# A change to a kernel

A Trainium2 kernel in raw Bass. Each change is traced through the code before it is run; then its result is given, and at the end why.

## The inputs

From the reference program:

~~~python
D_MODEL = 1024
BATCH = 1
SEQ = 128
DEPTH = 2
DEC_BATCH = 1
DEC_SEQ = 256
PAST_LEN = 128
GRID_W = 64
N_Q_HEADS = 8
N_KV_HEADS = 2
GQA_GROUP = N_Q_HEADS // N_KV_HEADS
HEAD_DIM = 64
AXIS_DIM = HEAD_DIM // 2
ATTN_WIDTH = N_Q_HEADS * HEAD_DIM
KV_WIDTH = N_KV_HEADS * HEAD_DIM
ROPE_THETA = 10000.0
Q_BLOCK = 128
HGRN_HEADS = 4
HGRN_K = 128
HGRN_V = 128
HGRN_WIDTH = HGRN_HEADS * HGRN_K
HGRN_CHUNK = 64
N_EXPERTS = 16
N_GROUPS = 4
EXPERTS_PER_GROUP = N_EXPERTS // N_GROUPS
TOP_K = 2
D_FF = 512
EPS = 1e-6
IN_WIDTHS = (ATTN_WIDTH, KV_WIDTH, KV_WIDTH, HGRN_WIDTH, HGRN_WIDTH, HGRN_WIDTH, HGRN_WIDTH, HGRN_WIDTH, D_MODEL, D_MODEL)
IN_COLS = ATTN_WIDTH + 2 * KV_WIDTH + 5 * HGRN_WIDTH + 2 * D_MODEL
kernel_name = 'hybrid_gqa_hgrn2_moe_diffusion_step'
F32 = jnp.float32
_drawn_inputs = setup_inputs
def setup_inputs(seed: int = 0) -> dict:
    key = jax.random.key(seed)
    ks = jax.random.split(key, 32)
    def nrm(k, shape, scale=1.0):
        return jax.random.normal(k, shape, F32) * scale
    return {
        'x_prompt': nrm(ks[0], (BATCH, SEQ, D_MODEL)),
        'x_sample': nrm(ks[1], (DEC_BATCH, DEC_SEQ, D_MODEL)),
        'cache_k': nrm(ks[2], (DEC_BATCH, DEPTH, N_KV_HEADS, PAST_LEN, HEAD_DIM)),
        'cache_v': nrm(ks[3], (DEC_BATCH, DEPTH, N_KV_HEADS, PAST_LEN, HEAD_DIM)),
        'state_fwd': nrm(ks[4], (DEC_BATCH, DEPTH, HGRN_HEADS, HGRN_K, HGRN_V), 0.5),
        'state_bwd': nrm(ks[5], (DEC_BATCH, DEPTH, HGRN_HEADS, HGRN_K, HGRN_V), 0.5),
        'c': nrm(ks[6], (DEC_BATCH, D_MODEL)),
        'c_ctx': nrm(ks[7], (D_MODEL,)),
        'norm1_w': 1.0 + nrm(ks[8], (DEPTH, D_MODEL), 0.02),
        'norm2_w': 1.0 + nrm(ks[9], (DEPTH, D_MODEL), 0.02),
        'w_mod': nrm(ks[10], (DEPTH, D_MODEL, 6 * D_MODEL), 0.5 * D_MODEL ** -0.5),
        'b_mod': nrm(ks[11], (DEPTH, 6 * D_MODEL), 0.02),
        'w_in': nrm(ks[12], (DEPTH, D_MODEL, IN_COLS), D_MODEL ** -0.5),
        'q_norm_w': 1.0 + nrm(ks[13], (DEPTH, HEAD_DIM), 0.02),
        'k_norm_w': 1.0 + nrm(ks[14], (DEPTH, HEAD_DIM), 0.02),
        'hgrn_lb_fwd': 1.0 + nrm(ks[15], (DEPTH, HGRN_WIDTH), 0.1),
        'hgrn_lb_bwd': 1.0 + nrm(ks[16], (DEPTH, HGRN_WIDTH), 0.1),
        'hgrn_norm_w': 1.0 + nrm(ks[17], (DEPTH, HGRN_V), 0.02),
        'w_br_attn': nrm(ks[18], (DEPTH, ATTN_WIDTH, D_MODEL), ATTN_WIDTH ** -0.5),
        'w_br_hgrn': nrm(ks[19], (DEPTH, HGRN_WIDTH, D_MODEL), HGRN_WIDTH ** -0.5),
        'w_out': nrm(ks[20], (DEPTH, D_MODEL, D_MODEL), D_MODEL ** -0.5),
        'w_router': nrm(ks[21], (D_MODEL, N_EXPERTS), D_MODEL ** -0.5),
        'b_router': nrm(ks[22], (N_EXPERTS,), 0.01),
        'w_exp_gate': nrm(ks[23], (DEPTH, N_EXPERTS, D_MODEL, D_FF), D_MODEL ** -0.5),
        'w_exp_up': nrm(ks[24], (DEPTH, N_EXPERTS, D_MODEL, D_FF), D_MODEL ** -0.5),
        'w_exp_down': nrm(ks[25], (DEPTH, N_EXPERTS, D_FF, D_MODEL), D_FF ** -0.5),
    }
def setup_inputs(seed=0):
    import zlib
    import numpy as np
    out = dict(_drawn_inputs(seed))
    spreads = {}
    factors = {'cache_k': 3.142,
     'state_fwd': 8.0,
     'state_bwd': 8.0,
     'norm1_w': 2.798,
     'q_norm_w': 8.0,
     'k_norm_w': 2.86,
     'hgrn_norm_w': 4.239}
    for name, (base, spread) in spreads.items():
        noise = np.random.default_rng([zlib.crc32(name.encode()), seed]).standard_normal(out[name].shape)
        drawn = base * np.exp(spread * noise) if base else spread * noise
        out[name] = __import__('jax').numpy.asarray(drawn.astype(out[name].dtype))
    for name, factor in factors.items():
        out[name] = (out[name] * factor).astype(out[name].dtype)
    return out
~~~

## The kernel

This version passes the check below. Parts that the changes do not touch are left out, as marked.

~~~python
from contextlib import ExitStack
import numpy as np
import concourse.bass as bass
from concourse import mybir
F32 = mybir.dt.float32
I32 = mybir.dt.int32
U8 = mybir.dt.uint8
ALU = mybir.AluOpType
ACT = mybir.ActivationFunctionType
AX = mybir.AxisListType
P = 128
D = 1024
KC = D // P
NT = 3
TOK = NT * P
DEPTH = 2
NQ, NKV, HD = 8, 2, 64
HH, HK = 4, 128
SEG = HH * NT
NE, NG, EPG = 16, 4, 4
FF = 512
BLK = 64
# ... lines 23 to 26 left out
YROWS = (NE + MAX_EXTRA) * BLK
FAR = 10000.0
NGATH = NE + 1
# ... lines 30 to 39 stand in the diff
MIX_SLOTS = 4
NU = [len(u) for u in MIX_UNITS]
UNIT_NO = [{u: n for n, u in enumerate(units)} for units in MIX_UNITS]
LAST_GROUP = {"q": NT - 1, "kv": NT - 1, "hq": HH - 1, "ff": HH - 1, "fb": HH - 1, "i": NT - 1, "g": NT - 1,
              "wba": KC - 1, "wbh": KC - 1}
def last_group(unit):
    kind, i = unit
    if kind == "mod":
        return unit
    if kind in ("ga", "gh"):
        return kind, 4 * i + 3
    return kind, NT * (i + 1) - 1 if kind == "wo" else LAST_GROUP[kind]
SLOT_LOADS = [[len([n for n in range(NU[L]) if n % MIX_SLOTS == s]) if s < MIX_SLOTS else 0 for s in range(6)]
              for L in range(DEPTH)]
FIRST_EXPERTS = [(4, 5, 3, 0, 1, 2)] + [(3, 0, 1, 2, 4, 5)] * (DEPTH - 1)
COL0 = {("q", 0): 0, ("kv", 0): 512, ("hq", 0): 768, ("ff", 0): 1280, ("fb", 0): 1792, ("i", 0): 2304,
        ("g", 0): 2816, ("ga", 0): 3328, ("ga", 1): 3840, ("gh", 0): 4352, ("gh", 1): 4864}
def mod_groups(first, last):
# ... lines 58 to 66 stand in the diff
GROUPS += [[g for g in GROUPS[0] if g[0] not in ("mod", "ms")]] * (DEPTH - 1)
ALL_GROUPS = [(L, g) for L in range(DEPTH) for g in GROUPS[L]]
GROUP_NO = {lg: n for n, lg in enumerate(ALL_GROUPS)}
ATT_STEPS = 4 * NT
ATT_AT = {g: k for k, g in enumerate([("hq", 3)] + [("ff", h) for h in range(HH)] + [("fb", h) for h in range(HH)]
# ... lines 72 to 78 stand in the diff
Y0 = 16 * (MAX_EXTRA * BLK // P) // 3
C_ID, C_TRI, C_ONE, C_IOTA, C_E64, C_OB, C_BEFORE, C_COS, C_SIN, C_SEL = 0, 128, 256, 384, 448, 464, 480, 496, 624, 752
NCONST = 784
def shape_constants():
# ... lines 83 to 90 left out
    for cnd in range(2):
        c[16 * cnd::32, C_SEL + 16 * cnd:C_SEL + 16 * (cnd + 1)] = 1.0
# ... lines 93 to 110 left out
def build(nc, a, o):
    y_prompt, y_sample, new_k, new_v, new_sf, new_sb = o
    mod_scr = nc.dram_tensor("mod_scr", [DEPTH, 2, 6 * D], F32, kind="Internal").ap()
    y_scr = nc.dram_tensor("y_scr", [YROWS, D], F32, kind="Internal").ap()
    with ExitStack() as ctx:
        def sb(name, shape, dt=F32):
# ... lines 117 to 121 left out
        hrow = sb("hrow", [P, NT, D])
        hT = sb("hT", [P, KC, TOK])
        modb = sb("modb", [P, 3, 2, D])
        nw = sb("nw", [P, D])
        gen = sb("gen", [P, 9240])
# ... lines 127 to 149 left out
        iota = const[:, C_IOTA:C_IOTA + BLK]
        S = ring[:, 4:6, :].rearrange("p a b -> p (a b)")
# ... lines 152 to 180 left out
        def g(n):
            off[0] += n
            assert off[0] <= 9240 - D
            return gen[:, off[0] - n:off[0]]
        Pm = g(NT * BLK).rearrange("p (t s) -> p t s", t=NT)
# ... lines 186 to 197 left out
        posm = g(NT * NPOS).rearrange("p (t e) -> p t e", t=NT)
        rlog = g(TOK)
        sc, sel, rank, top, oh0, oh1, selm, pos, t48, idxa = [g(NT * NE) for _ in range(10)]
        cmp1, cmp2 = g(192), g(192)
# ... lines 202 to 207 stand in the diff
        pS = ctx.enter_context(nc.psum_tensor("pS", [P, 2, 512], F32))
        pX = [ctx.enter_context(nc.psum_tensor(f"pX{i}", [P, 512], F32)) for i in range(4)]
        bank = [pG[0][:, :], pG[1][:, :], pS[:, 0, :], pS[:, 1, :]] + [x[:, :] for x in pX]
# ... lines 211 to 221 left out
        nw_in = sem("nw_in")
        ctx_in = sem("ctx_in")
        mod_stored = [sem("mod_stored0"), sem("mod_stored1")]
# ... lines 225 to 228 left out
        mods_in = sem("mods_in")
# ... lines 230 to 233 left out
        h_ready = sem("h_ready")
# ... lines 235 to 296 left out
        route_ready = sem("route_ready")
        e_P = sem("e_P")
        e_gather = sem("e_gather")
        e_xrow = sem("e_xrow")
        e_xTp = sem("e_xTp")
        e_xT = sem("e_xT")
# ... lines 303 to 316 left out
        yg_in = [sem(f"yg_in{t}") for t in range(NT)]
        x_done = sem("x_done")
        dve_own = sem("dve_own")
        pool_own = sem("pool_own")
        e_own = sem("e_own")
# ... lines 322 to 352 left out
        def mods_stored(m):
            return 32 * (m - MOD_FIRST) // 2
# ... lines 355 to 357 left out
        def _(sp):
            sp.dma_start(prow[0:8, :], a["c_ctx"].rearrange("(k c) -> k c", k=8)).then_inc(setup_in, 16)
            sp.dma_start(prow[8:16, :], a["c"].rearrange("b (k c) -> (b k) c", k=8)).then_inc(setup_in, 16)
# ... lines 361 to 363 left out
            sp.dma_start(const[:, :], a["consts"]).then_inc(setup_in, 16)
            ov = sp.alloc_register("sp_further")
            sp.reg_mov(ov, 0)
            def unit(L, name):
                s = UNIT_NO[L][name] % MIX_SLOTS
                kind, i = name
                dst = ring[:, s, :].rearrange("p (k n) -> p k n", k=KC)
# ... lines 371 to 373 left out
                elif kind == "wba" or kind == "wbh":
                    dst = ring[:, s, :].rearrange("p (k n) -> p k n", k=4)
                    src = a["w_br_attn" if kind == "wba" else "w_br_hgrn"][L].rearrange("(k p) n -> p k n", p=P)
                elif kind == "wo":
                    src = a["w_out"][L].rearrange("(k p) n -> p k n", p=P)[:, :, 512 * i:512 * (i + 1)]
                else:
                    width = 256 if kind == "kv" else 512
                    c0 = COL0[name]
                    dst = dst[:, :, 0:width]
                    src = a["w_in"][L].rearrange("(k p) n -> p k n", p=P)[:, :, c0:c0 + width]
                sp.dma_start(dst, src).then_inc(landed[s], 16)
            def expert(L, e, s0, part):
                if part < 2:
                    src = a[("w_exp_gate", "w_exp_up")[part]][L, e, :, :].rearrange("(k p) n -> p k n", p=P)
                    dst = ring[:, s0 + part, :].rearrange("p (k n) -> p k n", k=KC)
                else:
                    src = a["w_exp_down"][L, e, :, :].rearrange("(k p) n -> p k n", p=P)
                    dst = ring[:, s0 + part, :].rearrange("p (k n) -> p k n", k=4)
                return sp.dma_start(dst, src).then_inc(landed[s0 + part], 16)
            def further_done(e):
                sp.reg_add(ov, ov, sp.value_load(nov[0:1, bass.ds(e, 1)], min_val=0, max_val=5))
                sp.wait_ge(v_pe, sp.snap(ov) * 5 + 1)
            for L in range(DEPTH):
                for n, name in enumerate(MIX_UNITS[L]):
                    if n >= MIX_SLOTS:
                        sp.wait_ge(group, gno(L, last_group(MIX_UNITS[L][n - MIX_SLOTS])) + 1)
                    elif L > 0:
# ... lines 401 to 406 stand in the diff
                    unit(L, name)
                for slot in FIRST_EXPERTS[L]:
                    if slot < MIX_SLOTS:
                        last = max(n for n in range(NU[L]) if n % MIX_SLOTS == slot)
                        sp.wait_ge(group, gno(L, last_group(MIX_UNITS[L][last])) + 1)
                    elif slot == MIX_SLOTS:
                        sp.wait_ge(x_mid, 2 * NT * (L + 1))
                        if L == 0:
                            for s in (*e_ydma, v_dma):
                                sp.wait_ge(s, Y0)
                    expert(L, slot // 3, 3 * (slot // 3), slot % 3)
                sp.wait_ge(route_ready, L + 1)
                with sp.Fori(1, NE // 2) as p:
                    for j in range(2):
                        sp.wait_ge(e_up, p * 2 + (L * NE + j - 1))
# ... lines 422 to 424 left out
                        sp.wait_ge(e_down, p * 2 + (L * NE + j - 1))
                        expert(L, p * 2 + j, 3 * j, 2)
            sp.wait_ge(x_done, NT * (DEPTH - 1) + 1)
            sp.dma_start(y_prompt[0], xs[:, 0, :]).then_inc(out_done, 16)
            for t in range(1, NT):
                sp.wait_ge(x_done, NT * (DEPTH - 1) + t + 1)
                sp.dma_start(y_sample[0, (t - 1) * P:t * P, :], xs[:, t, :]).then_inc(out_done, 16)
            sp.wait_ge(out_done, 16 * NT)
            sp.wait_ge(st_stored, 16 * 2 * DEPTH)
            sp.wait_ge(kv_stored, 16 * 2 * DEPTH)
        @block.gpsimd
        def _(pool):
            own = [0]
            def link(ins):
                own[0] += 1
                ins.then_inc(pool_own, 1)
                pool.wait_ge(pool_own, own[0])
            def load_norm(L, which):
                src = a[("norm1_w", "norm2_w")[which]][L:L + 1, :]
                pool.dma_start(nw[:, :], src.broadcast_to([P, D])).then_inc(nw_in, 16)
            def load_mod(L, v, dst, s):
                for cnd in range(2):
                    src = mod_scr[L, cnd:cnd + 1, v * D:(v + 1) * D]
                    pool.dma_start(modb[:, dst, cnd, :], src.broadcast_to([P, D])).then_inc(s, 16)
            def mean_root(s, n, stat0, width, done):
                pool.wait_ge(s, n)
                return pool.tensor_tensor(stat[:, stat0:stat0 + width], stat[:, stat0:stat0 + width],
                                          half[:, 0:width], ALU.pow).then_inc(done, 1)
            pool.wait_ge(zeroed, 1)
            for L in range(DEPTH):
                pool.dma_start(brow[0:6 * D // P, L, :], a["b_mod"][L].rearrange("(r c) -> r c", c=P)).then_inc(layer_in, 16)
            load_norm(0, 0)
            pool.dma_start(xs[:, 0, :], a["x_prompt"][0]).then_inc(x_in, 16)
            pool.dma_start(xs[:, 1:3, :], a["x_sample"][0].rearrange("(t p) c -> p t c", p=P)).then_inc(x_in, 16)
            for n, (dst, name, w) in enumerate(((qnw, "q_norm_w", HD), (knw, "k_norm_w", HD), (hnw, "hgrn_norm_w", HK))):
                for L in range(DEPTH):
                    pool.dma_start(dst[:, L, :], a[name][L:L + 1, :].broadcast_to([P, w])).then_inc(small_in, 16)
            pool.dma_start(wr[:, :, :], a["w_router"].rearrange("(k p) e -> p k e", p=P)).then_inc(small_in, 16)
# ... lines 463 to 475 stand in the diff
                for u in range(2):
# ... lines 477 to 479 left out
                for d, n in enumerate(("state_fwd", "state_bwd")):
                    pool.dma_start(St[:, d, :, :], a[n][0, L].rearrange("h k v -> k h v")).then_inc(ctx_in, 16)
                load_norm(L, 1)
                for n in range(2 * NT):
# ... lines 484 to 492 left out
                    last = pool.tensor_tensor(x, x, bc(w, [P, heads, HD], 1), ALU.mult)
                    if t > 0:
# ... lines 495 to 502 left out
                        for b in range(2):
                            last = pool.tensor_tensor(B5[:, :, :, b, :], x5[:, :, :, 1 - b, :],
                                                      bc(sin[:, :, b, :], [P, heads, 2, 16], 1), ALU.mult)
                        link(last)
                        last = pool.tensor_tensor(x, A, B, ALU.add)
# ... lines 508 to 528 left out
                for d, dst in ((0, E[0]), (1, W[0])):
# ... lines 530 to 532 left out
                    pool.tensor_tensor(dst.rearrange("p (s t) -> p s t", s=SEG), end, Cs[d][:, :, 1 - d:129 - d],
# ... lines 534 to 536 left out
                for b in range(2):
                    pool.wait_ge(mod_stored[b], mods_stored(MOD_LATE if L == 0 else DEPTH * MODS))
                load_mod(L, 2, 2, gate_in)
# ... lines 540 to 542 left out
                load_mod(L, 3, 0, mods_in)
                load_mod(L, 4, 1, mods_in)
# ... lines 545 to 555 stand in the diff
        def _(act):
            def sync_group(L, name):
# ... lines 558 to 562 left out
            for i, r in enumerate(range(NE * BLK, YROWS, P)):
                act.dma_start(y_scr[r:r + P, :].rearrange("p (a c) -> p a c", a=4),
# ... lines 565 to 572 left out
            def mod_copy(m):
                ps = sync_group(0, ("mod", m))
                if 2 <= m < MOD_FIRST + 2:
                    act.wait_ge(mod_bc, min(m - 1, MOD_FIRST))
                elif m >= MOD_FIRST + 2:
                    act.wait_ge(mod_stored[m % 2], mods_stored(m - m % 2))
                act.copy(mod_parts(m), ps).then_inc(mod_evac, 1)
            def mod_store(m):
                ps = sync_group(0, ("ms", m))
                act.copy(mod_parts(m)[0:32, :], ps[0:32, :]).then_inc(ms_evac, 1)
                act.wait_ge(ms_evac, m - MOD_FIRST + 1)
# ... lines 584 to 594 stand in the diff
                            act.wait_ge(x_done, NT * (L - 1) + t + 1)
                    elif t == 0:
                        act.wait_ge(x_mid, 2 * NT * (L + 1))
                    act.activation(squares, xs[:, t, :], ACT.Square,
                                   accum_out=stat[:, t:t + 1]).then_inc(sq_done, 1)
                if L == 0 and which == 1:
                    mod_copy(MOD_LATE)
                    mod_copy(MOD_LATE + 1)
                for t in range(NT):
                    act.wait_ge(hT_made, 2 * NT * (2 * L + which) + 2 * t + 2)
# ... lines 605 to 627 left out
            for L in range(DEPTH):
                if L == 0:
                    for m in range(MOD_FIRST):
                        mod_copy(m)
                norm(L, 0)
                for h in range(HH - 1):
                    sync_group(L, ("hq", h))
                    act.activation(qh[:, h * TOK:(h + 1) * TOK], bank[gno(L, ("hq", h)) % 2][:, 0:TOK],
# ... lines 636 to 642 left out
                act.dma_start(new_v[0, L].rearrange("g k d -> k g d"),
                              Vt[:, 0, :].rearrange("p (g d) -> p g d", g=NKV)).then_inc(kv_stored, 16)
# ... lines 645 to 650 stand in the diff
                    for h in range(HH):
                        ps = sync_group(L, (kind, h))
# ... lines 653 to 658 stand in the diff
                    else:
                        act.wait_ge(C_ready, 2 * L + 1)
                    act.activation(scratch, kg[d], ACT.Ln).then_inc(ln_done, 1)
                for t in range(NT):
# ... lines 663 to 668 stand in the diff
                    if ("g", t) in ATT_AT:
                        att(L, ATT_AT[("g", t)])
                lev(L, 0)
                lev(L, 1)
                for j in range(KC):
                    ps = sync_group(L, ("ga", j))
# ... lines 675 to 681 stand in the diff
                                lev(L, LEV_AT[("mod", m + i)] + 2)
                        mod_store(m)
                        mod_store(m + 1)
# ... lines 685 to 699 left out
                for d in range(2):
                    dst = (new_sf, new_sb)[d][0, L].rearrange("h k v -> k h v")
                    act.dma_start(dst, St_out[:, d, :, :]).then_inc(st_stored, 16)
# ... lines 703 to 725 left out
                act.wait_ge(route_ready, L + 1)
# ... lines 727 to 758 left out
        def _(dve):
            own = [0]
            def link(ins):
                own[0] += 1
                ins.then_inc(dve_own, 1)
                dve.wait_ge(dve_own, own[0])
# ... lines 765 to 774 left out
            for cnd in range(2):
                ins = dve.tensor_copy(cst[:, :, cnd, :], bc(bank[2][:, 8 * cnd:8 * cnd + 8], [P, KC, 16], 2))
            ins.then_inc(cst_ready, 1)
            link(dve.tensor_copy(lraw[:, :], bank[2][:, 16:32]))
            lr = lraw[:, :].rearrange("p (d l h) -> p l d h", d=2, l=DEPTH)
            lb4 = lbe[:, :, :].rearrange("p n (d h) -> p n d h", d=2)
            link(dve.tensor_tensor(lb4[:, 0], lr[:, 0], lr[:, 1], ALU.max))
            for l in range(DEPTH):
# ... lines 783 to 785 left out
            link(dve.tensor_tensor(lbe[:, 0, :], lbe[:, 1, :], lbe[:, 2, :], ALU.add))
# ... lines 787 to 789 left out
            link(dve.tensor_tensor(lbe[:, 0, :], lbe[:, 1, :], lbe[:, 2, :], ALU.add))
            dve.tensor_tensor(lbT[:, 0].rearrange("p d h -> p (d h)"), lbe[:, 1, :], lbe[:, 1, :], ALU.subtract)
# ... lines 792 to 806 stand in the diff
                for t in range(NT):
                    cnd = min(t, 1)
                    link(dve.scalar_tensor_tensor(hrow[:, t, :], xs[:, t, :], stat[:, t:t + 1], modb[:, 1, cnd, :],
                                                  ALU.mult, ALU.mult))
                    dve.tensor_tensor(hrow[:, t, :], hrow[:, t, :], modb[:, 0, cnd, :], ALU.add).then_inc(h_ready, 1)
# ... lines 812 to 839 left out
            def lev(L, s):
                lev_mask(L, s - 2)
                if s < LEV_STEPS:
                    if s >= 2:
                        dve.wait_ge(lv_mm, LEV_TILES * L + NT * (s - 1))
                    if s < 2 * NLEV:
                        m, d = 64 >> (s // 2), s % 2
                        dve.wait_ge(lv_E, 2 * NLEV * L + s + 1)
                        Wv, Ev, qv, kv = (x.rearrange("p (s b u m) -> p s b u m", s=SEG, u=2, m=m)
# ... lines 849 to 869 left out
            def fin(L, i, dst, src):
                dve.wait_ge(fin_E, 4 * L + i + 1)
                dve.tensor_tensor(dst, dst, src, ALU.mult).then_inc(fin_W, 1)
# ... lines 873 to 875 left out
            dve.wait_ge(nw_in, 16)
            for m in range(MOD_FIRST):
                dve.wait_ge(mod_bc, m + 1)
                cut = slice(512 * (m % 2), 512 * (m % 2 + 1))
                for cnd in range(2):
                    ps, dst = bank[2 + 2 * (m % 3) + cnd], modb[:, m // 2, cnd, cut]
# ... lines 882 to 886 left out
            dve.wait_ge(mod_bcv, MOD_FIRST)
            further = dve.alloc_register("dve_further")
            dve.reg_mov(further, 0)
            for L in range(DEPTH):
# ... lines 891 to 897 left out
                for n in range(2 * NT):
# ... lines 899 to 911 left out
                    dve.tensor_scalar(ms, ms, 1.0 / HD, EPS, ALU.mult, ALU.add).then_inc(qk_ms, 1)
                def hq(h):
# ... lines 914 to 926 left out
                for d, kind in enumerate(("ff", "fb")):
                    for h in range(HH):
                        dve.wait_ge(f_sig, 2 * HH * L + HH * d + h + 1)
                        x = kg[d][:, h * TOK:(h + 1) * TOK]
                        dve.tensor_scalar(x, x, omT[:, L, d, h:h + 1], lbT[:, L, d, h:h + 1], ALU.mult,
                                          ALU.add).then_inc(f_done, 1)
# ... lines 933 to 937 left out
                    dve.tensor_scalar(kg[d], kg[d], -1.0, 1.0, ALU.mult, ALU.add).then_inc(C_ready, 1)
# ... lines 939 to 971 left out
                for t in range(NT):
# ... lines 973 to 976 left out
                    dve.tensor_scalar(ms, ms, 1.0 / HK, EPS, ALU.mult, ALU.add).then_inc(o_ms, 1)
# ... lines 978 to 988 left out
                for j in range(KC):
# ... lines 990 to 993 left out
                    dve.tensor_tensor(mergedT[:, j, :], mergedT[:, j, :], gs[:, j % 2, :], ALU.add).then_inc(merged, 1)
                dve.wait_ge(gate_in, 16 * (4 * L + 2))
                for n in range(2 * NT):
                    i, t = n // NT, n % NT
                    ps = sync_group(L, ("wo", n))
                    dve.tensor_tensor(wo_tmp[:, n % 2, :], ps, modb[:, 2, min(t, 1), 512 * i:512 * (i + 1)],
                                      ALU.mult).then_inc(wo_evac, 1)
                    dve.wait_ge(wo_evac, 2 * NT * L + n + 1)
# ... lines 1002 to 1007 stand in the diff
                dve.wait_ge(rt_sc, L + 1)
                def t3(x):
                    return x.rearrange("p (t e) -> p t e", t=NT)
                def ranks(out, x, n):
# ... lines 1012 to 1018 left out
                    link(dve.tensor_tensor(b4, xi, xj, ALU.is_equal))
                    b3 = cmp2[:, 0:16 * n].rearrange("p (n c) -> p n c", c=16)
                    link(dve.tensor_tensor(b3, b3, bc(before, [P, n, 16], 1), ALU.mult))
                    link(dve.tensor_tensor(cmp1[:, 0:16 * n], cmp1[:, 0:16 * n], cmp2[:, 0:16 * n], ALU.add))
                    link(dve.tensor_reduce(out.rearrange("p (n j) -> p n j", j=4), a4, AX.X, ALU.add))
                link(dve.tensor_tensor(t3(sel), t3(sc), bc(br[:, :], [P, NT, NE], 1), ALU.add))
                ranks(rank, sel, NT * NG)
                link(dve.scalar_tensor_tensor(top, rank, 1.5, sel, ALU.is_lt, ALU.mult))
                link(dve.tensor_reduce(gsum, top.rearrange("p (n j) -> p n j", j=4), AX.X, ALU.add))
# ... lines 1028 to 1030 left out
                for val, oh in ((0.0, oh0), (1.0, oh1)):
                    ins = dve.scalar_tensor_tensor(oh.rearrange("p (n j) -> p n j", j=4),
                                                   rank.rearrange("p (n j) -> p n j", j=4), val, gbb,
                                                   ALU.is_equal, ALU.mult)
                link(ins)
                dve.tensor_tensor(selm, oh0, oh1, ALU.add).then_inc(rt_sel, 1)
                dve.wait_ge(rt_sel, L + 1)
                link(dve.tensor_tensor(t48, sc, selm, ALU.mult))
                link(dve.tensor_reduce(wsum, t3(t48), AX.X, ALU.add))
                link(dve.reciprocal(wrec, wsum))
                for c, oh in enumerate((oh0, oh1)):
                    link(dve.tensor_tensor(t48, sc, oh, ALU.mult))
                    link(dve.tensor_reduce(wgt[:, c, :], t3(t48), AX.X, ALU.add))
                    link(dve.tensor_tensor(wgt[:, c, :], wgt[:, c, :], wrec, ALU.mult))
                dve.wait_ge(rt_pos, L + 1)
                dve.tensor_copy(pos, bank[4][:, 0:NT * NE])
                link(dve.tensor_copy(cnt, bank[4][:, NT * NE:NT * NE + NE]))
# ... lines 1048 to 1053 stand in the diff
                dve.tensor_copy(nov[:, :], novf[0:1, :])
                link(dve.tensor_tensor_scan(ovs, ones[:, 0:NE], novf, 0.0, ALU.mult, ALU.add))
                link(dve.tensor_tensor(ovs, ovs, novf, ALU.subtract))
                link(dve.scalar_tensor_tensor(ob, ovs, float(BLK), const[:, C_OB:C_OB + NE], ALU.mult, ALU.add))
                link(dve.scalar_tensor_tensor(t3(idxa), t3(pos), float(BLK), bc(ob, [P, NT, NE], 1),
                                              ALU.is_ge, ALU.mult))
                link(dve.tensor_tensor(idxa, idxa, pos, ALU.add))
                link(dve.tensor_tensor(t3(idxa), t3(idxa), bc(const[:, C_E64:C_E64 + NE], [P, NT, NE], 1), ALU.add))
                for c, oh in enumerate((oh0, oh1)):
                    link(dve.tensor_tensor(t48, idxa, oh, ALU.mult))
# ... lines 1064 to 1083 stand in the diff
                dve.wait_ge(e_xTp, NGATH * L + 1)
                dve.tensor_copy(xT_view(xT[0]), xT_src(4)).then_inc(e_xT, 1)
                with dve.Fori(0, NE // 2) as p:
                    for j in range(2):
# ... lines 1088 to 1094 left out
                        one_hot(Pm, posm[:, :, bass.ds(p * 2 + (j + 2), 1)], e_P)
                        dve.wait_ge(e_aTp, n + 1)
                        dve.tensor_copy(aT_dst(aT), aT_src(5)).then_inc(e_aT, 1)
                        dve.wait_ge(e_xTp, m + 2)
                        dve.tensor_copy(xT_view(xT[1 - j]), xT_src(4)).then_inc(e_xT, 1)
                        dve.tensor_scalar(pv.unsqueeze(2), posm[:, :, bass.ds(p * 2 + j, 1)], 1.0, None,
                                          ALU.mult).then_inc(e_own, 1)
                        dve.wait_ge(e_own, n + 1)
                        more = dve.value_load(nov[0:1, bass.ds(p * 2 + j, 1)], min_val=0, max_val=5)
                        with dve.If(more > 0):
                            with dve.Fori(0, more):
                                b = dve.snap(further)
                                dve.tensor_scalar(pv, pv, -float(BLK), None, ALU.add).then_inc(v_dve, 1)
                                dve.wait_ge(v_dve, b * 7 + 1)
                                one_hot(Pov, pv, v_dve)
# ... lines 1110 to 1112 left out
                                dve.tensor_copy(xT_view(xT_o), xT_src(7)).then_inc(v_dve, 1)
# ... lines 1114 to 1117 left out
                                dve.tensor_copy(aT_dst(aT_o), aT_src(6)).then_inc(v_dve, 1)
                                dve.wait_ge(v_pe, b * 5 + 6)
# ... lines 1120 to 1129 stand in the diff
                    dve.tensor_tensor(xs[:, t, :], xs[:, t, :], y0, ALU.add).then_inc(x_done, 1)
        @block.tensor
        def _(pe):
# ... lines 1133 to 1140 left out
            def bank_read(n):
                L, (kind, i) = ALL_GROUPS[n]
                s, count = EVAC[kind](L, i)
# ... lines 1144 to 1151 left out
            def mod(m):
                w = unit_in(0, ("mod", m))
                ps = start_group(0, ("mod", m))
                if m == 0:
                    pe.wait_ge(layer_in, 16 * DEPTH)
                for k in range(KC // 4):
                    for q in range(4):
                        pe.matmul(ps[32 * q:32 * q + 32, :], cst[:, 2 * q + k, :, :].rearrange("p c r -> p (c r)"),
                                  w[:, 2 * q + k, :], start=(k == 0), stop=(k == 1 and q > 0))
                for j in range(4):
                    r = 4 * (m % MODS) + j
                    ins = pe.matmul(ps[0:32, P * j:P * (j + 1)], ident[:, r:r + 1].broadcast_to([P, 32]),
                                    brow[:, m // MODS, :], start=False, stop=(j == 3))
                finish_group(ins)
            def mod_sum(m):
                ps = start_group(0, ("ms", m))
# ... lines 1168 to 1173 stand in the diff
                    pe.wait_ge(mod_bcv, m - 2)
                for cnd in range(2):
                    c0 = C_SEL + 16 * cnd
                    ins = pe.matmul(bank[2 + 2 * (m % 3) + cnd], const[:, c0:c0 + 1].broadcast_to([P, P]),
# ... lines 1178 to 1190 left out
            def norm(L, which):
                n = 2 * L + which
                for t in range(NT):
                    pe.wait_ge(h_ready, NT * n + t + 1)
# ... lines 1195 to 1289 left out
            for L in range(DEPTH):
# ... lines 1291 to 1293 left out
                else:
# ... lines 1295 to 1298 left out
                    mod_broadcast(MOD_FIRST - 1)
# ... lines 1300 to 1303 left out
                w = unit_in(L, ("kv", 0))
                for t in range(NT):
                    rows(L, ("kv", t), w, 256, t)
                w = unit_in(L, ("hq", 0))
                for h in range(HH - 1):
                    cols(L, ("hq", h), w, P * h, hT, KC)
# ... lines 1310 to 1318 left out
                    ins.then_inc(qk_T, 1)
                cols(L, ("hq", HH - 1), w, P * (HH - 1), hT, KC)
# ... lines 1321 to 1337 stand in the diff
                        w = unit_in(L, ("ga", j // 4))
# ... lines 1339 to 1345 stand in the diff
                                lev(L, LEV_AT[("mod", m + i)])
                        mod_sum(m)
                        mod_sum(m + 1)
# ... lines 1349 to 1412 left out
                if L == 0:
                    mod_sum(MOD_LATE)
                    mod_sum(MOD_LATE + 1)
                    mod(MOD_LATE + 2)
# ... lines 1417 to 1420 left out
                if L == 0:
                    mod(MOD_LATE + 3)
                pe.wait_ge(rt_sel, L + 1)
                for t in range(NT + 1):
                    before = list(range(min(t, NT)))
                    for i, tt in enumerate(before):
# ... lines 1427 to 1431 left out
                ins.then_inc(rt_pos, 1)
# ... lines 1433 to 1445 stand in the diff
                        m = p * 2 + (L * NGATH + j)
# ... lines 1447 to 1455 left out
                        pe.wait_ge(e_P, p * 2 + (L * NPOS + j + 2))
                        pe.wait_ge(e_xrow, m + 1)
                        gather64(bank[0], Pm).then_inc(e_gather, 1)
# ... lines 1459 to 1505 left out
~~~

## The check

Each version is built for the chip and then run in the instruction-level simulator with its race detector on. The run must end, and the outputs must be finite and agree with the reference within bounds. A version can fail by a data race, a semaphore race, a deadlock, NaN or inf, wrong values, a read of memory that it has not written, or a refusal by the build. The simulator fills memory that was never written with NaN and refuses most reads of bytes that still belong to an earlier tile. The race detector takes semaphore waits and drains, with what follows from them, as order. Queue order serves between TensorE's matmuls and transposes, except in the row-tile case below; on another engine it does not order a compute instruction's write after an earlier compute instruction's read, whatever the distance. It also counts as data races, when nothing orders them, two engines on one PSUM bank and 32-partition quadrant, reads included; two matmuls from different row tiles of one tiling mode into one bank and quadrant; and two Pool instructions in which different Q7 cores both read or both write the same 16 partitions, the cores being counted from each operand's start partition. A wait on an engine's compute instruction covers its earlier compute instructions. Most reads of SBUF or PSUM bytes last written under another tensor's name are refused, padding included.

## Change 1, to the kernel above

~~~diff
--- before.py
+++ after.py
@@ -30,10 +30,13 @@
 NPOS = NE + 2
 MODS = 12
 MOD_FIRST = 4
+MOD_BEHIND = {"hq": 4, "ff": 6, "fb": 8, "i": 10}
+MOD_LEV = 12
 MOD_LATE = 20
 MIX_UNITS = [[("mod", m) for m in range(MOD_FIRST)]
-             + [("q", 0), ("kv", 0), ("hq", 0), ("ff", 0), ("fb", 0), ("i", 0), ("g", 0), ("ga", 0), ("ga", 1)]
-             + [("mod", m) for m in range(MOD_FIRST, MOD_LATE)]
+             + [("q", 0), ("kv", 0)]
+             + [u for kind, m in MOD_BEHIND.items() for u in ((kind, 0), ("mod", m), ("mod", m + 1))]
+             + [("g", 0), ("ga", 0), ("ga", 1)] + [("mod", m) for m in range(MOD_LEV, MOD_LATE)]
              + [("wba", 0), ("gh", 0), ("gh", 1), ("wbh", 0), ("wo", 0), ("wo", 1)]
              + [("mod", m) for m in range(MOD_LATE, DEPTH * MODS)]]
 MIX_UNITS += [[u for u in MIX_UNITS[0] if u[0] != "mod"]] * (DEPTH - 1)
@@ -58,9 +61,9 @@
     return [(kind, m + i) for m in range(first, last, 2) for kind in ("mod", "ms") for i in range(2)]
 GROUPS = [[("mod", m) for m in range(MOD_FIRST)]
           + [("q", t) for t in range(NT)] + [("kv", t) for t in range(NT)]
-          + [("hq", h) for h in range(HH)] + [("ff", h) for h in range(HH)] + [("fb", h) for h in range(HH)]
-          + [("i", t) for t in range(NT)] + [("g", t) for t in range(NT)]
-          + [("ga", j) for j in range(KC)] + mod_groups(MOD_FIRST, MOD_LATE)
+          + [g for kind, m in MOD_BEHIND.items()
+             for g in [(kind, i) for i in range(NT if kind == "i" else HH)] + mod_groups(m, m + 2)]
+          + [("g", t) for t in range(NT)] + [("ga", j) for j in range(KC)] + mod_groups(MOD_LEV, MOD_LATE)
           + [("wba", j) for j in range(KC)]
           + [(k, j) for j in range(KC) for k in ("gh", "wbh")]
           + [("wo", n) for n in range(2 * NT)] + mod_groups(MOD_LATE, DEPTH * MODS)]
@@ -72,7 +75,7 @@
                                      + [("i", t) for t in range(NT)] + [("g", 0), ("g", 1)])}
 NLEV = 7
 LEV_STEPS = 2 * NLEV + 1
-LEV_AT = {g: k for k, g in enumerate([("ga", j) for j in range(KC)] + [("mod", m) for m in range(4, 11)])}
+LEV_AT = {g: k for k, g in enumerate([("ga", j) for j in range(KC)] + [("mod", m) for m in range(MOD_LEV, MOD_LATE - 1)])}
 LEV_TILES = LEV_STEPS * NT
 O_BANK = (6, 7, 2)
 SMALL_LOADS = 16 * 9
@@ -202,6 +205,7 @@
         gsum, grank, gb = g(12), g(12), g(12)
         cnt, novf, ovs, ob = g(16), g(16), g(16), g(16)
         idxf, wsum, wrec = g(6), g(NT), g(NT)
+        results = gen[:, 0:2 * NT * D].rearrange("p (t c d) -> p t c d", t=NT, c=2)
         zeros = S[:, 7936:8192]
         masks32 = S[:, 0:LEV_STEPS * P].bitcast(I32)
         pG = [ctx.enter_context(nc.psum_tensor(f"pG{i}", [P, 512], F32)) for i in range(2)]
@@ -401,6 +405,8 @@
                         if n == 0:
                             sp.wait_ge(e_down, L * NE - 1)
                             further_done(NE - 2)
+                        if n == 2:
+                            sp.wait_ge(yg_in[NT - 1], 32 * L)
                         if n == 3:
                             sp.wait_ge(e_down, L * NE)
                             further_done(NE - 1)
@@ -463,13 +469,6 @@
             pool.dma_start(br[:, :], a["b_router"].rearrange("(a e) -> a e", a=1).broadcast_to([P, NE])).then_inc(small_in, 16)
             pool.dma_start(masks32, a["masks"]).then_inc(small_in, 16)
             for L in range(DEPTH):
-                if L > 0:
-                    load_norm(L, 0)
-                    for b in range(2):
-                        pool.wait_ge(mod_stored[b], mods_stored(DEPTH * MODS))
-                    for v in range(2):
-                        pool.wait_ge(x_done, NT * (L - 1) + v + 1)
-                        load_mod(L, v, v, mods_in)
                 mean_root(ms_done, 2 * L + 1, 0, NT, rstd_done)
                 pool.wait_ge(h_ready, 2 * NT * L + NT)
                 ck = a["cache_k"][0, L].rearrange("g k d -> k g d")
@@ -545,11 +544,16 @@
                 mean_root(ms_done, 2 * L + 2, 0, NT, rstd_done)
                 pool.wait_ge(x_mid, 2 * NT * (L + 1))
                 load_mod(L, 5, 2, gate_in)
+                if L + 1 < DEPTH:
+                    pool.wait_ge(h_ready, 2 * NT * (L + 1))
+                    load_norm(L + 1, 0)
+                    load_mod(L + 1, 0, 0, mods_in)
+                    load_mod(L + 1, 1, 1, mods_in)
                 pool.wait_ge(y_all, L + 1)
+                pool.wait_ge(e_own, NE * (L + 1))
                 for t in range(NT):
                     for c in range(2):
-                        dst = modb[:, t, c, :] if t < 2 else hrow[:, c, :]
-                        pool.indirect_dma_start(dst, None, y_scr[:, :],
+                        pool.indirect_dma_start(results[:, t, c, :], None, y_scr[:, :],
                                                 bass.IndirectOffsetOnAxis(ap=idx[:, c, t:t + 1], axis=0)
                                                 ).then_inc(yg_in[t], 16)
         @block.scalar
@@ -584,11 +588,18 @@
                 for cnd in range(2):
                     dst = mod_scr[m // MODS, cnd:cnd + 1, 512 * (m % MODS):512 * (m % MODS + 1)]
                     act.dma_start(dst, mod_parts(m)[16 * cnd:16 * cnd + 1, :]).then_inc(mod_stored[m % 2], 16)
+            def mods_behind(L, kind):
+                if L == 0:
+                    m = MOD_BEHIND[kind]
+                    mod_copy(m)
+                    mod_copy(m + 1)
+                    mod_store(m)
+                    mod_store(m + 1)
             def norm(L, which):
                 for t in range(NT):
                     squares = hrow[:, t, :]
                     if which == 0:
-                        squares = gen[:, D * t:D * (t + 1)]
+                        squares = gen[:, D * (2 * NT + t):D * (2 * NT + t + 1)]
                         if L == 0:
                             act.wait_ge(x_in, 32)
                         else:
@@ -645,6 +656,7 @@
                 ps = sync_group(L, ("hq", HH - 1))
                 act.activation(qh[:, (HH - 1) * TOK:HH * TOK], ps[:, 0:TOK], ACT.Sigmoid).then_inc(sig_done, 1)
                 att(L, 0)
+                mods_behind(L, "hq")
                 if L > 0:
                     act.wait_ge(st_stored, 16 * 2 * L)
                 for d, kind in enumerate(("ff", "fb")):
@@ -653,6 +665,7 @@
                         act.activation(kg[d][:, h * TOK:(h + 1) * TOK], ps[:, 0:TOK],
                                        ACT.Sigmoid).then_inc(f_sig, 1)
                         att(L, ATT_AT[(kind, h)])
+                    mods_behind(L, kind)
                     act.wait_ge(f_done, 2 * HH * L + HH * (d + 1))
                     if d == 0:
                         act.wait_ge(qk_ready, 2 * NT * (L + 1))
@@ -663,6 +676,7 @@
                     ps = sync_group(L, ("i", t))
                     act.copy(v_rows[:, t, :], ps).then_inc(vrow_ready, 1)
                     att(L, ATT_AT[("i", t)])
+                mods_behind(L, "i")
                 for t in range(NT):
                     ps = sync_group(L, ("g", t))
                     act.activation(sg[:, t, :], ps, ACT.Sigmoid).then_inc(sig_done, 1)
@@ -675,7 +689,7 @@
                     act.activation(mergedT[:, j, :], ps[:, 0:TOK], ACT.Sigmoid).then_inc(ga_ready, 1)
                     lev(L, LEV_AT[("ga", j)] + 2)
                 if L == 0:
-                    for m in range(MOD_FIRST, MOD_LATE, 2):
+                    for m in range(MOD_LEV, MOD_LATE, 2):
                         for i in range(2):
                             mod_copy(m + i)
                             if ("mod", m + i) in LEV_AT:
@@ -792,15 +806,17 @@
             link(dve.tensor_tensor(lbT[:, 1].rearrange("p d h -> p (d h)"), lbe[:, 0, :], lbe[:, 1, :], ALU.subtract))
             link(dve.tensor_scalar(omT[:, :, :, :].rearrange("p l d h -> p (l d h)"),
                                    lbT[:, :, :, :].rearrange("p l d h -> p (l d h)"), -1.0, 1.0, ALU.mult, ALU.add))
+            def norm_scale(n):
+                dve.wait_ge(mods_in, 16 * 4 * n)
+                dve.wait_ge(nw_in, 16 * (n + 1))
+                for cnd in range(2):
+                    ins = dve.scalar_tensor_tensor(modb[:, 1, cnd, :], modb[:, 1, cnd, :], 1.0, nw[:, :],
+                                                   ALU.add, ALU.mult)
+                link(ins)
             def norm(L, which):
                 n = 2 * L + which
-                if n > 0:
-                    dve.wait_ge(mods_in, 16 * 4 * n)
-                    dve.wait_ge(nw_in, 16 * (n + 1))
-                    for cnd in range(2):
-                        ins = dve.scalar_tensor_tensor(modb[:, 1, cnd, :], modb[:, 1, cnd, :], 1.0, nw[:, :],
-                                                       ALU.add, ALU.mult)
-                    link(ins)
+                if which == 1:
+                    norm_scale(n)
                 dve.wait_ge(sq_done, NT * (n + 1))
                 dve.tensor_scalar(stat[:, 0:NT], stat[:, 0:NT], 1.0 / D, EPS, ALU.mult, ALU.add).then_inc(ms_done, 1)
                 dve.wait_ge(rstd_done, n + 1)
@@ -1002,6 +1018,19 @@
                     x = xs[:, t, 512 * i:512 * (i + 1)]
                     dve.tensor_tensor(x, x, wo_tmp[:, n % 2, :], ALU.add).then_inc(x_mid, 1)
                 norm(L, 1)
+                def one_hot(dst, where, done):
+                    for t in range(NT):
+                        ins = dve.tensor_scalar(dst[:, t, :], iota, where[:, t:t + 1] if len(where.shape) == 2
+                                                else where[:, t, :], None, ALU.is_equal)
+                    ins.then_inc(done, 1)
+                def xT_view(dst):
+                    return dst.rearrange("p (a c) s -> p c a s", a=2)
+                def xT_src(b):
+                    return bank[b].rearrange("p (c a s) -> p c a s", c=4, a=2)
+                def aT_dst(dst):
+                    return dst.rearrange("p (a c) s -> p c a s", a=2)
+                def aT_src(b):
+                    return bank[b][:, 0:256].rearrange("p (c a s) -> p c a s", c=2, a=2)
                 dve.wait_ge(st_stored, 16 * 2 * (L + 1))
                 dve.wait_ge(rt_log, L + 1)
                 dve.tensor_copy(rlog[0:NE, :], bank[2][0:NE, 0:TOK]).then_inc(rt_logv, 1)
@@ -1048,6 +1077,7 @@
                 dve.memset(posm, FAR)
                 link(dve.tensor_scalar(t48, selm, -FAR, FAR, ALU.mult, ALU.add))
                 link(dve.tensor_tensor(posm[:, :, 0:NE], t3(pos), t3(t48), ALU.add))
+                one_hot(Pm, posm[:, :, 0:1], e_P)
                 link(dve.tensor_scalar(novf, cnt, float(BLK), None, ALU.is_gt))
                 for b in range(2, TOK // BLK):
                     link(dve.scalar_tensor_tensor(novf, cnt, float(BLK * b), novf, ALU.is_gt, ALU.add))
@@ -1064,20 +1094,6 @@
                     link(dve.tensor_reduce(idxf[:, NT * c:NT * (c + 1)], t3(t48), AX.X, ALU.add))
                 dve.tensor_copy(idx[:, :, :].rearrange("p c t -> p (c t)"), idxf).then_inc(route_ready, 1)
                 dve.wait_ge(route_ready, L + 1)
-                def one_hot(dst, where, done):
-                    for t in range(NT):
-                        ins = dve.tensor_scalar(dst[:, t, :], iota, where[:, t:t + 1] if len(where.shape) == 2
-                                                else where[:, t, :], None, ALU.is_equal)
-                    ins.then_inc(done, 1)
-                def xT_view(dst):
-                    return dst.rearrange("p (a c) s -> p c a s", a=2)
-                def xT_src(b):
-                    return bank[b].rearrange("p (c a s) -> p c a s", c=4, a=2)
-                def aT_dst(dst):
-                    return dst.rearrange("p (a c) s -> p c a s", a=2)
-                def aT_src(b):
-                    return bank[b][:, 0:256].rearrange("p (c a s) -> p c a s", c=2, a=2)
-                one_hot(Pm, posm[:, :, 0:1], e_P)
                 dve.wait_ge(e_gather, NGATH * L + 1)
                 dve.tensor_copy(xrow, bank[0]).then_inc(e_xrow, 1)
                 one_hot(Pm, posm[:, :, 1:2], e_P)
@@ -1120,10 +1136,12 @@
                                 dve.wait_ge(v_dma, b * 32 + Y0)
                                 dve.tensor_copy(y_o, bank[7]).then_inc(v_dve, 1)
                                 dve.reg_add(further, further, 1)
+                if L + 1 < DEPTH:
+                    norm_scale(2 * (L + 1))
                 dve.wait_ge(gate_in, 16 * (4 * L + 4))
                 for t in range(NT):
                     dve.wait_ge(yg_in[t], 32 * (L + 1))
-                    y0, y1 = (modb[:, t, 0, :], modb[:, t, 1, :]) if t < 2 else (hrow[:, 0, :], hrow[:, 1, :])
+                    y0, y1 = results[:, t, 0, :], results[:, t, 1, :]
                     link(dve.tensor_scalar(y0, y0, wgt[:, 0, t:t + 1], None, ALU.mult))
                     link(dve.scalar_tensor_tensor(y0, y1, wgt[:, 1, t:t + 1], y0, ALU.mult, ALU.add))
                     link(dve.tensor_tensor(y0, y0, modb[:, 2, min(t, 1), :], ALU.mult))
@@ -1168,6 +1186,13 @@
                 pe.wait_ge(mod_evac, m + 1)
                 finish_group(pe.matmul(ps[0:32, :], const[:, C_SEL:C_SEL + 32], mod_parts(m),
                                        start=True, stop=True))
+            def mods_behind(L, kind):
+                if L == 0 and kind in MOD_BEHIND:
+                    m = MOD_BEHIND[kind]
+                    mod(m)
+                    mod(m + 1)
+                    mod_sum(m)
+                    mod_sum(m + 1)
             def mod_broadcast(m):
                 pe.wait_ge(mod_evac, m + 1)
                 if m >= 3:
@@ -1321,17 +1346,20 @@
                 pe.wait_ge(qT_ready, NT * (L + 1))
                 pe.wait_ge(kT_ready, NKV * (L + 1))
                 att(L, 0)
+                mods_behind(L, "hq")
                 for kind in ("ff", "fb"):
                     w = unit_in(L, (kind, 0))
                     for h in range(HH):
                         cols(L, (kind, h), w, P * h, hT, KC)
                         att(L, ATT_AT[(kind, h)])
+                    mods_behind(L, kind)
                 for kind in ("i", "g"):
                     w = unit_in(L, (kind, 0))
                     for t in range(NT):
                         rows(L, (kind, t), w, 512, t)
                         if (kind, t) in ATT_AT:
                             att(L, ATT_AT[(kind, t)])
+                    mods_behind(L, kind)
                 pe.wait_ge(at_outv, ATT_STEPS * (L + 1))
                 for j in range(KC):
                     if j % 4 == 0:
@@ -1339,7 +1367,7 @@
                     cols(L, ("ga", j), w, P * (j % 4), hT, KC)
                     lev(L, LEV_AT[("ga", j)])
                 if L == 0:
-                    for m in range(MOD_FIRST, MOD_LATE, 2):
+                    for m in range(MOD_LEV, MOD_LATE, 2):
                         for i in range(2):
                             mod(m + i)
                             if ("mod", m + i) in LEV_AT:
@@ -1433,13 +1461,13 @@
                 if L == 0:
                     mod_sum(MOD_LATE + 2)
                     mod_sum(MOD_LATE + 3)
-                pe.wait_ge(route_ready, L + 1)
                 pe.wait_ge(e_P, NPOS * L + 1)
                 for i in range(2):
                     bank_read(gno(L, GROUPS[L][-1]) - i)
                 gather64(bank[0], Pm).then_inc(e_gather, 1)
                 pe.wait_ge(e_xrow, NGATH * L + 1)
                 turn(bank[4], xrow, 4).then_inc(e_xTp, 1)
+                pe.wait_ge(route_ready, L + 1)
                 with pe.Fori(0, NE // 2) as p:
                     for j in range(2):
                         n = p * 2 + (L * NE + j)
~~~

### Trace

1. The diff in order.
- - `MOD_BEHIND` and `MOD_LEV`: mods 4..11 move behind `hq`, `ff`, `fb` and `i`; mods 12..19 stay in the loop that calls `lev`. `MIX_UNITS`, `GROUPS` and `LEV_AT` follow.
- `results`: a [P,3,2,1024] view of `gen[:, 0:6144]`.
- SP: a wait on `yg_in[2]` before unit 2 of layer 1.
- Pool: the next layer's `nw` and `modb[0:2]` loads move ahead of `y_all`. An `e_own` wait is added, and gathers go to `results`.
- ACT: `mods_behind` is added, and squares move to columns 6144..9215 of `gen`.
- DVE: `norm_scale` is split out and the first `one_hot` comes earlier.
- PE: `mods_behind` is added, and the `route_ready` wait follows the first gather and turn.

2. Does load order still match use? Layer 0 units are mod0..3 (n=0..3), q 4, kv 5, hq 6, mod4 7, mod5 8, ff 9, mod6 10, mod7 11, fb 12, then mod8, mod9, i, mod10, mod11, g, ga0, ga1 and mod12 onward. PE calls them in this order, except that it calls `wbh` before `gh1`. Unit 7 uses slot 3 and waits for the last group of mod3; unit 10 uses slot 2 and waits for `("hq", 3)`, which precedes mod4 on PE. The count stays 24 + 15 = 39. Layer 1 filters out the mods and keeps its old sequence. No cycle here.

3. Do ACT and PE agree on groups? Behind hq, PE runs mod(4), mod(5), mod_sum(4), mod_sum(5). ACT copies 4 and 5, then stores 4 and 5. `GROUPS` has mod4, mod5, ms4, ms5. Both run `att(L, 0)` before hq's mods, and the attention step of each kind's last head or tile before that kind's mods. For `g`, PE's helper does nothing because of `kind in MOD_BEHIND`. Group banks are 0 and 1, by the group number modulo 2.

4. Are the `mod_parts` waits right at the new places? mod_copy(4) waits `mod_bc` 3, and mod_copy(5) waits 4. mod_copy(6) waits `mod_stored[0]` at 32*(6-4)//2 = 32, the two DMAs of store 4. mod_copy(12) waits 128, the stores of 4, 6, 8 and 10. mod_copy(20) waits 256. Each is the total of all earlier stores of that parity, so partial completions cannot meet it.

5. Is `lev` complete? `LEV_AT` holds 8 `ga` entries and mods 12..18, seven more: indices 0..14. `LEV_STEPS` is 15. Before it was 8 plus mods 4..10, also 15. ACT's +2 still reaches 16. The loops now start at `MOD_LEV`, so mod 12 has index 8.

6. Can the early layer-1 loads overwrite live vectors? Pool waits `h_ready` 2*NT*1 = 6, which the last add of norm(0,1) brings. That add reads `modb[:, 0]`; earlier DVE reads of `modb[:, 1]` and `nw` are linked. Values 0 and 1 of layer 1 come from mods 12..15, whose stores are covered by pool's earlier `mods_stored(MOD_LATE)` wait. The removed wait for all 24 mods is not needed by them. Value 2 of layer 1 still waits `mods_stored(DEPTH * MODS)`.

7. Are their counts exact? `mods_in` reaches 64 for norm(0,1) and 128 for the new loads. `nw_in` goes 16, 32, 48. `norm_scale(2)` waits 128 and 48. The second batch is issued only after `h_ready` 6, past DVE's wait for 64. norm(1,0) no longer scales; the scaling after layer 0's expert loop does it once, and norm(1,1) calls its own.

8. Do gathers land on live expert data? `one_hot` for posm columns 2..17 writes `Pm`; PE makes 17 gathers against 18 fills, so `y_all` need not cover the last fill. `pool.wait_ge(e_own, NE * (L + 1))` covers it: expert 15's `pv` write brings 16 and follows that fill on DVE. The wait covers earlier DVE instructions. The overflow path's final buffers depend on the unprinted producer of `y_all`, which had to cover every `y_scr` store already.

9. Are the `results` views read soundly? 3*2*1024 = 6144 columns fit in 9240. DVE waits `yg_in[t]` at 32*(L+1), two gathers of 16. Layer 1 squares occupy 6144..7167, 7168..8191 and 8192..9215: no overlap with results. Writers of columns 0..6143 in layer 1 follow ACT's three `x_done` waits or later links.

10. Does the new squares range hit something else? `g` asserts `off[0] <= 9240 - D`, so columns 8216..9239 belong to something outside `g`; the t=2 square covers 8192..9215. If `mod_parts` lived there, PE's broadcast of mod 3 could race with the square, since only `x_in` is waited just ahead of it in layer 0. The definition of `mod_parts` is left out. The question stays open and cannot be counted as a finding; likewise whether the moved mods share bytes with mixer buffers, or `wgt` with `gen`.

11. Is the first expert gather safe earlier? `posm` is linked before `one_hot`, `e_P` is NPOS*L+1, and PE waits it. `bank_read` still guards the last two groups before bank 0 is written. Bank 4's position sums are copied by DVE before `e_P`, so `turn` into bank 4 follows those reads. DVE's `xrow` copy still follows `route_ready`, and PE waits `e_xrow`. The register loop comes after PE's `route_ready`.

12. Can SP's new wait hang? `yg_in[2]` needs 32 in layer 1. Its gathers need layer 0's experts, all of whose weights SP issued earlier. They need no layer-1 unit. The next increments come after layer 1's experts, which need this wait passed.

13. Weighing: every printed count closes. The riskiest new access is the gather into `results` over `Pm`, closed by the `e_own` wait with `y_all`. The residual risk is the t=2 square over the reserved tail, which would be a data race if it fails. The forecast is a pass with moderate confidence.

Verdict before the run: it passes the check (chance of passing: 60 in 100).

### Result

The version passed the check.

## Why change 1 passed

A near version failed with a data race:

~~~text
RaceCondition: Single-core race (core 0)
WRITE(gen) without proper synchronization with prior op WRITE(gen) which is DVE instruction #547, but this WRITE is only synchronized with DVE instructions through #546. The current op is SDMA packets on SWDGE queue 0 (qPoolDynamic) engines 0,1,2,3,4,5,6,7,8,9,10,11,12,13,14,15 (#33 on engine 0).
Prior Instruction I-2781 : DVE TensorCopy wait:S[e_xTp]>=R[DVE_tmp_2751] out=[dt.float32@gen_set+704:[[9240, 128], [64, 4], [256, 2], [1, 64]]] in=[dt.float32@pX0_set:[[512, 128], [1, 512]]]  update:S[e_xT]++1
[cut]
~~~

From that version to this one:

~~~diff
--- before.py
+++ after.py
@@ -551,4 +551,5 @@
                     load_mod(L + 1, 1, 1, mods_in)
                 pool.wait_ge(y_all, L + 1)
+                pool.wait_ge(e_own, NE * (L + 1))
                 for t in range(NT):
                     for c in range(2):
~~~

The riskiest change is that the six gathers of results now write `results = gen[:, 0:2 * NT * D]`, columns 0 to 6143 of `gen`, where the expert working buffers live. Before the change they went to `modb` and `hrow`, so none of the expert working buffers in `gen` lay under them.

The near version has everything except `pool.wait_ge(e_own, NE * (L + 1))`. Its message names the pair: a DVE TensorCopy into `gen_set+704`, waiting on `e_xTp` and raising `e_xT`, against packets on `qPoolDynamic`. The copy's eight blocks of 64 cover columns 704 to 1215. It is `dve.tensor_copy(xT_view(xT[1 - j]), xT_src(4))`, #547, while Pool was ordered only through #546.

In the loop `one_hot(Pm, ...)` and the `aT` copy come just before it. The last trip's `xT` copy takes the transposed rows of the 17th gather out of PSUM, and no expert consumes them, so `y_all` likely reaches only the `aT` copy; its producer is left out.

The next DVE instruction writes `pv` and raises `e_own`. Sixteen experts bring it to 16 in layer 0 and 32 in layer 1, exactly the awaited values. By the stated rule of the check, a wait on an engine's compute instruction covers its earlier compute instructions, so the `xT` copy is ordered before the gathers.

The trace in hindsight. The forecast was right. Step 8 decided it by finding the added `e_own` wait, but picked the wrong write. "so `y_all` need not cover the last fill" is false: that fill of `Pm` stands before the `aT` copy, and the near run was ordered through #546. The reported write was #547, the last `xT` copy. Its counts hold: 18 fills, 17 gathers, `e_own` at 16. Step 13 repeats the slip with "the gather into `results` over `Pm`"; the pair was the gather and the `xT` copy.

Steps 8 and 10 rested on left-out lines: the producer of `y_all`, the overflow path, and where `mod_parts` and `wgt` lie. The pass shows no race there in the simulator; it says nothing about the chip.

To carry over. When a DMA destination is moved onto a loop's working buffers, find the last trip's prefetch writes that nobody consumes, and check that a wait covers the last of them, since the final result's semaphore need not.
